# A change to a kernel

A Trainium2 kernel in Tile for eight cores. Each change is traced through the code before it is run; then its result is given, and at the end why.

## The reference

~~~python
import jax, jax.numpy as jnp
from jax import lax
import numpy as np
D_MODEL = 1024
BATCH = 1
SEQ = 1024
DEPTH = 2
P_DIM = 256
N_MIXERS = 2
CONV_WIDTH = 3
M_HEADS = 4
QK_HEAD = D_MODEL // 2 // M_HEADS
V_HEAD = D_MODEL // M_HEADS
QK_DIM = M_HEADS * QK_HEAD
V_DIM = M_HEADS * V_HEAD
MLSTM_IN = 2 * QK_DIM + 2 * V_DIM + 2 * M_HEADS
CHUNK = 64
D_FF = 2816
EPS = 1e-6
N_CONV_LAYERS = (DEPTH + 1) // 2
N_MLSTM_LAYERS = DEPTH // 2
kernel_name = "hybrid_shortconv_mlstm_convglu_sandwich"
def rms_norm(x, g):
    xf = x.astype(jnp.float32)
    y = xf * lax.rsqrt(jnp.mean(xf * xf, axis=-1, keepdims=True) + EPS)
    return (y * g.astype(jnp.float32)).astype(x.dtype)
def causal_dwconv(x, w):
    k = w.shape[0]
    return lax.conv_general_dilated(
        x, w.astype(x.dtype)[:, None, :], window_strides=(1,), padding=((k - 1, 0),),
        dimension_numbers=("NWC", "WIO", "NWC"), feature_group_count=x.shape[-1])
def short_conv_mixer(x, w_in, w_conv, w_out):
    b_gate, c_gate, u = jnp.split(x @ w_in, 3, axis=-1)
    return (b_gate * causal_dwconv(c_gate * u, w_conv)) @ w_out
def mlstm_chunk_step(carry, xs):
    c_state, n_state, m_state = carry
    q, k, v, ig, lf = xs
    b = jnp.cumsum(lf, axis=-1)
    causal = jnp.tril(jnp.ones((CHUNK, CHUNK), dtype=bool))
    log_d = jnp.where(causal, b[..., :, None] - b[..., None, :] + ig[..., None, :], -jnp.inf)
    log_inter = b + m_state[..., None]
    m_row = jnp.maximum(log_inter, jnp.max(log_d, axis=-1))
    w_intra = jnp.exp(log_d - m_row[..., None])
    w_inter = jnp.exp(log_inter - m_row)
    s = jnp.einsum("bhld,bhsd->bhls", q, k) * w_intra
    num = w_inter[..., None] * jnp.einsum("bhld,bhde->bhle", q, c_state) + jnp.einsum("bhls,bhse->bhle", s, v)
    den = w_inter * jnp.einsum("bhld,bhd->bhl", q, n_state) + jnp.sum(s, axis=-1)
    h = num / jnp.maximum(jnp.abs(den), jnp.exp(-m_row))[..., None]
    b_last = b[..., -1]
    log_a = b_last[..., None] - b + ig
    m_new = jnp.maximum(b_last + m_state, jnp.max(log_a, axis=-1))
    decay = jnp.exp(b_last + m_state - m_new)
    w_a = jnp.exp(log_a - m_new[..., None])
    c_new = decay[..., None, None] * c_state + jnp.einsum("bhs,bhsd,bhse->bhde", w_a, k, v)
    n_new = decay[..., None] * n_state + jnp.einsum("bhs,bhsd->bhd", w_a, k)
    return (c_new, n_new, m_new), h
def mlstm_mixer(x, w_in, gate_bias, head_norm, w_out):
    bsz, seq, _ = x.shape
    nc = seq // CHUNK
    q, k, v, o, ig, fg = jnp.split(
        x @ w_in, [QK_DIM, 2 * QK_DIM, 2 * QK_DIM + V_DIM, 2 * QK_DIM + 2 * V_DIM,
                   2 * QK_DIM + 2 * V_DIM + M_HEADS], axis=-1)
    gb = gate_bias.astype(jnp.float32)
    ig = ig.astype(jnp.float32) + gb[:M_HEADS]
    lf = jax.nn.log_sigmoid(fg.astype(jnp.float32) + gb[M_HEADS:])
    def to_chunks(t, dh):
        return t.astype(jnp.float32).reshape(bsz, nc, CHUNK, M_HEADS, dh).transpose(1, 0, 3, 2, 4)
    def gate_chunks(t):
        return t.reshape(bsz, nc, CHUNK, M_HEADS).transpose(1, 0, 3, 2)
    qc = to_chunks(q, QK_HEAD)
    kc = to_chunks(k, QK_HEAD) * (QK_HEAD ** -0.5)
    vc = to_chunks(v, V_HEAD)
    init = (jnp.zeros((bsz, M_HEADS, QK_HEAD, V_HEAD), jnp.float32),
            jnp.zeros((bsz, M_HEADS, QK_HEAD), jnp.float32),
            jnp.zeros((bsz, M_HEADS), jnp.float32))
    _, h = lax.scan(mlstm_chunk_step, init, (qc, kc, vc, gate_chunks(ig), gate_chunks(lf)))
    h = h.transpose(1, 0, 3, 2, 4).reshape(bsz, seq, M_HEADS, V_HEAD)
    h = h * lax.rsqrt(jnp.mean(h * h, axis=-1, keepdims=True) + EPS)
    h = (h.reshape(bsz, seq, V_DIM) * head_norm.astype(jnp.float32)).astype(x.dtype)
    return (h * jax.nn.sigmoid(o)) @ w_out
def conv_glu(x, w_up, w_conv, w_down):
    g, u = jnp.split(x @ w_up, 2, axis=-1)
    return (jax.nn.gelu(causal_dwconv(g, w_conv), approximate=True) * u) @ w_down
def setup_float32(seed: int = 0) -> dict:
    key = jax.random.key(0)
    ks = jax.random.split(key, 24)
    def nrm(k, shape, scale):
        return jax.random.normal(k, shape, jnp.float32) * scale
    def gain(k, shape):
        return 1.0 + 0.05 * jax.random.normal(k, shape, jnp.float32)
    forget_bias = jnp.linspace(3.0, 6.0, M_HEADS, dtype=jnp.float32)
    gate_bias = jnp.concatenate([
        nrm(ks[12], (N_MLSTM_LAYERS, M_HEADS), 0.1),
        forget_bias[None, :] + nrm(ks[13], (N_MLSTM_LAYERS, M_HEADS), 0.1)], axis=-1)
    return {
        "x": nrm(ks[0], (BATCH, SEQ, D_MODEL), 1.0),
        "p": nrm(ks[1], (DEPTH, BATCH, SEQ, P_DIM), 1.0),
        "norm_mix_pre": gain(ks[2], (DEPTH, D_MODEL)),
        "norm_mix_post": gain(ks[3], (DEPTH, D_MODEL)),
        "norm_ffn_pre": gain(ks[4], (DEPTH, D_MODEL)),
        "norm_ffn_post": gain(ks[5], (DEPTH, D_MODEL)),
        "sc_w_in": nrm(ks[6], (N_CONV_LAYERS, D_MODEL, 3 * D_MODEL), D_MODEL ** -0.5),
        "sc_w_conv": nrm(ks[7], (N_CONV_LAYERS, CONV_WIDTH, D_MODEL), CONV_WIDTH ** -0.5),
        "sc_w_out": nrm(ks[8], (N_CONV_LAYERS, D_MODEL, D_MODEL), D_MODEL ** -0.5),
        "ml_w_in": nrm(ks[9], (N_MLSTM_LAYERS, D_MODEL, MLSTM_IN), D_MODEL ** -0.5),
        "ml_gate_bias": gate_bias,
        "ml_head_norm": gain(ks[10], (N_MLSTM_LAYERS, V_DIM)),
        "ml_w_out": nrm(ks[11], (N_MLSTM_LAYERS, V_DIM, D_MODEL), V_DIM ** -0.5),
        "ffn_w_up": nrm(ks[14], (DEPTH, D_MODEL, 2 * D_FF), D_MODEL ** -0.5),
        "ffn_w_conv": nrm(ks[15], (DEPTH, CONV_WIDTH, D_FF), CONV_WIDTH ** -0.5),
        "ffn_w_down": nrm(ks[16], (DEPTH, D_FF, D_MODEL), D_FF ** -0.5),
        "ple_norm_gate": gain(ks[17], (DEPTH, D_MODEL)),
        "ple_w_gate": nrm(ks[18], (DEPTH, D_MODEL, D_MODEL), D_MODEL ** -0.5),
        "ple_w_proj": nrm(ks[19], (DEPTH, P_DIM, D_MODEL), P_DIM ** -0.5),
        "ple_norm_out": gain(ks[20], (DEPTH, D_MODEL)),
    }
def reference_float32(x, p, norm_mix_pre, norm_mix_post, norm_ffn_pre, norm_ffn_post,
              sc_w_in, sc_w_conv, sc_w_out, ml_w_in, ml_gate_bias, ml_head_norm, ml_w_out,
              ffn_w_up, ffn_w_conv, ffn_w_down, ple_norm_gate, ple_w_gate, ple_w_proj, ple_norm_out):
    for i in range(DEPTH):
        j = i // N_MIXERS
        h = rms_norm(x, norm_mix_pre[i])
        if i % N_MIXERS == 0:
            y = short_conv_mixer(h, sc_w_in[j], sc_w_conv[j], sc_w_out[j])
        else:
            y = mlstm_mixer(h, ml_w_in[j], ml_gate_bias[j], ml_head_norm[j], ml_w_out[j])
        x = x + rms_norm(y, norm_mix_post[i])
        y = conv_glu(rms_norm(x, norm_ffn_pre[i]), ffn_w_up[i], ffn_w_conv[i], ffn_w_down[i])
        x = x + rms_norm(y, norm_ffn_post[i])
        gate = jax.nn.sigmoid(rms_norm(x, ple_norm_gate[i]) @ ple_w_gate[i])
        x = x + rms_norm(gate * (p[i] @ ple_w_proj[i]), ple_norm_out[i])
    return x
_drawn_inputs = setup_float32
def setup_float32(seed=0):
    import zlib
    import numpy as np
    out = dict(_drawn_inputs(seed))
    spreads = {}
    factors = {'ple_norm_gate': 3.884}
    for name, (base, spread) in spreads.items():
        noise = np.random.default_rng([zlib.crc32(name.encode()), seed]).standard_normal(out[name].shape)
        drawn = base * np.exp(spread * noise) if base else spread * noise
        out[name] = __import__('jax').numpy.asarray(drawn.astype(out[name].dtype))
    for name, factor in factors.items():
        out[name] = (out[name] * factor).astype(out[name].dtype)
    return out
def setup_inputs():
    return {k: jnp.asarray(v).astype(jnp.bfloat16) for k, v in setup_float32(0).items()}
def reference(**inputs):
    out = reference_float32(**{k: v.astype(jnp.float32) for k, v in inputs.items()})
    return jax.tree.map(lambda v: v.astype(jnp.bfloat16), out)
~~~

## The kernel

This version passes the check below. Parts that the changes do not touch are left out, as marked.

~~~python
import numpy as np
import concourse.bass as bass
from concourse import masks, mybir
from concourse.libnrt import (
    PhysicalAddress,
    get_dma_mask_from_physical,
    logical_to_physical_core_id,
)
from concourse.kernels.custom_comms.operand import DstId, remote_transfer
BF = mybir.dt.bfloat16
F32 = mybir.dt.float32
I32 = mybir.dt.int32
# ... lines 13 to 16 left out
NT = 134
HALO = 6
W = NT // 2
BIG = -1.0e30
NCONST = 32
ENGINES = {mybir.EngineType.PE, mybir.EngineType.Activation, mybir.EngineType.DVE, mybir.EngineType.Pool}
XNS = 2000
def input_shard_spec():
    half = "hbm"
    return {
        "sc_w_conv": (None, None, half),
        "sc_w_out": (None, half, None),
        "ml_head_norm": (None, half),
        "ml_w_out": (None, half, None),
        "ffn_w_conv": (None, None, half),
# ... lines 32 to 48 left out
class Buf:
# ... lines 50 to 53 left out
    def __getitem__(self, key):
        if self.tile is None:
            self.tile = self.make()
        return self.tile[key]
# ... lines 58 to 63 left out
class Graph:
    LAT = {"PE": 150, "ACT": 130, "DVE": 140, "POOL": 130, "SP": 1800}
    def __init__(self):
        self.ops, self.writer, self.readers = [], {}, {}
        self.lead = 0
    TABLES = {"gelu": ("gelu",), "exp": ("exp",), "tanh": ("gelu", "exp"), "softplus": ("softplus",)}
    def op(self, eng, dur, fn, r=(), w=(), lat=None, tab=None):
        return self.any([(eng, dur, fn)], r, w, lat, tab)
    def any(self, choices, r=(), w=(), lat=None, tab=None):
        o = Op(choices, self.LAT[choices[0][0]] if lat is None else lat)
        o.tab = self.TABLES.get(tab)
        o.lead = self.lead
# ... lines 76 to 94 left out
    def order(self):
# ... lines 96 to 100 left out
        for o in self.ops:
            o.rank += o.lead
# ... lines 103 to 108 left out
        while ready:
            best = None
            for o, t in ready.items():
# ... lines 112 to 121 left out
                for eng, dur, fn in o.choices:
# ... lines 123 to 125 left out
                    key = (at // 60 if len(o.choices) == 1 else (at + dur // 4) // 60, -o.rank)
                    if best is None or key < best[0]:
                        best = (key, at, eng, dur, fn, o)
# ... lines 129 to 148 left out
        return sorted(done, key=lambda o: o.start)
    def emit(self, fill):
        end = None
        for o in self.order():
            if o.eng == "PE":
# ... lines 154 to 158 left out
class Kernel:
    def __init__(self, tc, ins, outs, sb, ps):
        self.tc, self.nc, self.ins, self.out = tc, tc.nc, ins, outs[0]
        self.sb, self.ps = sb, ps
        self.flip = 0
        self.loads = []
        self.spreads = {}
    def alt(self):
        self.flip ^= 1
        return self.flip
    def evac(self, out, in_, scale=None):
        if self.alt():
            self.nc.scalar.copy(out=out, in_=in_)
        else:
            self.nc.vector.tensor_copy(out=out, in_=in_)
    def up(self):
        return self.ps.tile([128, 512], F32, name="up", tag="up", bufs=4)
# ... lines 176 to 180 left out
    def pair(self, sends, sem):
        cc = self.cc
        for arm in self.arms():
            r = arm.logical % 8
            e = r % 2
            for to in (1 - e, e):
                d = self.core_of(arm, r - e + to)
                pa = PhysicalAddress.from_phys(d)
                dst, src = sends(e, to)
                cc.remote_dma(
                    dst, src, remote_sem=sem, pid=pa.pnc, routing_id=pa.rid,
# ... lines 192 to 206 left out
        sb = self.sb
# ... lines 208 to 214 left out
    def constants(self):
        nc, sb = self.nc, self.sb
        self.ident = sb.tile([128, 128], BF, name="ident")
        masks.make_identity(nc, self.ident[:])
        self.ident32 = sb.tile([2, 2], F32, name="ident32")
        nc.vector.tensor_copy(out=self.ident32[:], in_=self.ident[0:2, 0:2])
        self.ones_d = sb.tile([128, 128], BF, name="ones_d")
        nc.vector.memset(self.ones_d[:], 1.0 / 1024)
        self.ones_z = sb.tile([128, 128], BF, name="ones_z")
        nc.vector.memset(self.ones_z[:], 1.0 / 4096)
        hi = float(np.frombuffer((np.frombuffer(np.float32(EPS).tobytes(), np.uint32) & 0xFFFF0000).tobytes(), np.float32)[0])
        self.eps_hi = sb.tile([1, 256], BF, name="eps_hi")
        self.eps_lo = sb.tile([1, 256], BF, name="eps_lo")
        for t, v in ((self.eps_hi, hi), (self.eps_lo, EPS - hi)):
            nc.vector.memset(t[:, 0:128], v)
            nc.vector.memset(t[:, 128:256], 1.0)
        self.zeros = sb.tile([128, 512], BF, name="zeros")
        nc.gpsimd.memset(self.zeros[:], 0.0)
        self.ones2 = sb.tile([2, 128], F32, name="ones2")
        nc.vector.memset(self.ones2[:], 1.0)
        self.selneg = sb.tile([2, 2, 128], F32, name="selneg")
        for h in range(2):
            nc.vector.tensor_scalar(
                out=self.selneg[:, h, :], in0=self.ones2[:], scalar1=self.ident32[:, h : h + 1],
                scalar2=-1.0, op0=OP.mult, op1=OP.mult)
        self.negmask = sb.tile([128, 128], BF, name="negmask")
        nc.gpsimd.memset(self.negmask[:], 0.0)
        nc.gpsimd.affine_select(
            out=self.negmask[:], in_=self.negmask[:], pattern=[[1, 128]],
            compare_op=OP.is_ge, fill=BIG, base=0, channel_multiplier=-1)
    def load_small(self):
        nc, sb, ins = self.nc, self.sb, self.ins
        sync = nc.sync
# ... lines 248 to 253 stand in the diff
        halo = nc.s_assert_within(
            sync.snap(p * 256 - ((p + 3) // 4) * 6), 0, 762,
            skip_runtime_bounds_check_because="p is 0 to 3: 0, 250, 506 or 762")
        idx = sync.snap(p * 256 + e * W)
        first = nc.s_assert_within(
            sync.snap(idx - ((idx + 1023) // 1024) * HALO), 0, 829,
            skip_runtime_bounds_check_because="0 on rank 0, else p * 256 + e * 67 - 6")
        xt = self.xt = sb.tile([W, 2, 1024], BF, name="xt", tag="xt")
# ... lines 262 to 268 stand in the diff
        table = nc.inline_tensor(core_constants(), name="core_numbers")
        act = nc.scalar
        apid = act.partition_id()
        self.cn = sb.tile([128, NCONST], F32, name="cn")
        act.dma_start(out=self.cn[:], in_=table[bass.ds(apid, 1), :, :].rearrange("o p c -> (o p) c"))
# ... lines 274 to 312 stand in the diff
        for n, name in enumerate(self.norms):
            for l in range(2):
                i = (n * 2 + l) * 8
                self.gain[name, l] = cols[:, i : i + 8]
        for l in range(2):
# ... lines 318 to 328 stand in the diff
            g.op("DVE", dur, fn, r=[tp], w=["gains"])
    def load_p(self):
        nc, sb, g, sync, pp = self.nc, self.sb, self.g, self.nc.sync, self.ins["p"]
        pt = self.buf([128, 2, 2, 256], BF, "pt", "pt", 1)
# ... lines 333 to 340 stand in the diff
                self.turn_p(l, s, pt, ph)
    def turn_p(self, l, s, pt, ph):
        nc, g = self.nc, self.g
        t = self.pT[l, s] = self.sb.tile([128, 2, NT], BF, name=f"pT{l}{s}")
        tp = self.pbuf([128, 2, NT], BF, "tp", "up", 4)
        def flip():
            for k in range(2):
                nc.tensor.transpose(tp[:, k, HALO:NT], pt[:, l, s, k * 128 : (k + 1) * 128], self.ident[:])
                if s == 0:
                    nc.tensor.transpose(tp[:, k, 0:HALO], ph[:, l, k * 128 : (k + 1) * 128], self.ident[0:6, 0:6])
        g.op("PE", 300, flip, r=[(pt, l), ph], w=[tp])
        self.copy(256, lambda: t[:, :, HALO:NT], lambda: tp[:, :, HALO:NT], [tp], [("pT", l, s, 1)])
        if s == 0:
            g.op("DVE", 90, lambda: nc.vector.tensor_scalar(
                out=t[:, :, 0:HALO], in0=tp[:, :, 0:HALO], scalar1=self.cn[:, 0:1], scalar2=None, op0=OP.mult), r=[tp], w=[("pT", l, s, 0)])
        else:
            g.op("DVE", 90, lambda: nc.vector.tensor_copy(out=t[:, :, 0:HALO], in_=self.pT[l, 0][:, :, 128:NT]), r=[("pT", l, 0, 1)], w=[("pT", l, s, 0)])
    def load_x(self):
        nc, sb, g = self.nc, self.sb, self.g
        self.x = [sb.tile([128, 8, W], BF, name=f"x{s}") for s in range(2)]
        for s in self.leading(0, 1):
            tp = self.pbuf([128, 8, 72], BF, "tp", "up", 4)
            x = self.x[s]
            def flip(s=s, tp=tp):
                for k in range(8):
                    nc.tensor.transpose(tp[:, k, 0:W], self.xt[:, s, k * 128 : (k + 1) * 128], self.ident[0:W, 0:W])
            g.op("PE", 500, flip, r=[("xt", s)], w=[tp])
            g.op("DVE", 340, lambda tp=tp, x=x: nc.vector.tensor_copy(out=x[:], in_=tp[:, :, 0:W]), r=[tp], w=[("x", s)])
            if s == 0:
                g.op("DVE", 100, lambda x=x: nc.vector.tensor_scalar(
                    out=x[:, :, 0:HALO], in0=x[:, :, 0:HALO], scalar1=self.cn[:, 1:2], scalar2=None, op0=OP.mult), r=[("x", s)], w=[("x", s)])
    AHEAD = 6
    def load(self, out, in_):
        d = self.nc.sync.dma_start(out=out, in_=in_)
        if len(self.loads) >= self.AHEAD:
            self.tc.add_manual_dep(
                d.ins, self.loads[-self.AHEAD].ins.name,
                mybir.DependencyInfo(mybir.DependencyClass.Sync, mybir.DependencyReason.DATA), reason="pace")
        self.loads.append(d)
    def load_in(self, w, segs, tag):
        total = sum(n for _, n in segs)
        t = self.buf([128, 8, total], BF, "w_" + tag, "w_" + tag, 1)
        def go():
            at = 0
            for start, n in segs:
                src = w[:, bass.ds(start, n)].rearrange("(k p) c -> p k c", p=128)
                kk = max(1, min(8, 512 // n))
                for k in range(0, 8, kk):
# ... lines 389 to 395 stand in the diff
        e = self.e
        self.wsc = [
            self.load_in(w, [(e * 512 + (1024 * seg + 256 * j), 256) for seg in range(3)], f"in{j}") for j in range(2)
        ]
    def load_out(self, w, nk, tag):
        res = []
        for i in range(2):
            t = self.buf([128, nk, 512], BF, f"w_{tag}{i}", f"w_{tag}{i}", 1)
            def go(i=i, t=t):
                src = w[:, i * 512 : i * 512 + 512].rearrange("(k p) c -> p k c", p=128)
                for k in range(nk):
                    self.load(t[:, k], src[:, k])
            self.g.op("SP", nk * 400, go, w=[t])
            res.append(t)
        return res
    GROUPS = ((0, 3), (3, 3), (6, 3), (9, 2))
    def load_up(self, l):
        w = self.ins["ffn_w_up"][l]
        e = self.e
        self.wup = []
        for g, (c0, n) in enumerate(self.GROUPS):
            self.wup.append(self.load_in(
                w, [(e * 1408 + (c0 * 128 + 2816 * gu), n * 128) for gu in range(2)], f"up{g}"))
    def load_ple(self, l):
        wg, wp = self.ins["ple_w_gate"][l], self.ins["ple_w_proj"][l]
        gate = self.wgate = self.buf([128, 8, 512], BF, "w_gate", "w_gate", 1)
        proj = self.wproj = self.buf([128, 2, 512], BF, "w_proj", "w_proj", 1)
        def go():
            for k in range(8):
                self.load(gate[:, k], wg[k * 128 : k * 128 + 128, :])
        self.g.op("SP", 3200, go, w=[gate])
        self.g.op("SP", 800, lambda: self.load(proj[:], wp.rearrange("(k p) c -> p k c", p=128)), w=[proj])
    def load_ml(self):
        w = self.ins["ml_w_in"][0]
# ... lines 430 to 435 left out
    def pbuf(self, shape, dtype, name, tag, bufs):
        return Buf(self.ps, shape, dtype, name, tag, bufs)
    def upbuf(self):
        return self.pbuf([128, 512], F32, "up", "up", 4)
    def spread(self, key):
        if key not in self.spreads:
            name, _ = key
            t = self.buf([128, 8, W], BF, "g_" + name, "g_" + name, 1)
            self.g.op("POOL", 600, lambda: self.nc.gpsimd.tensor_copy(
                out=t[:], in_=self.gain[key].unsqueeze(2).to_broadcast([128, 8, W])), r=["gains_0" if name == "norm_mix_pre" else "gains"], w=[t])
            self.spreads[key] = t
        return self.spreads[key]
# ... lines 448 to 457 left out
    def warm(self, n):
        t = self.ps.tile([128, 512], F32, name="warm", tag="warm", bufs=1)
        for _ in range(n):
            self.nc.tensor.matmul(t[:], lhsT=self.ident[:], rhs=self.zeros[:], start=True, stop=True)
    def inv_rms(self, sq, ones, name):
        nc, g = self.nc, self.g
        ms = self.pbuf([128, 256], F32, "ms", "ms", 1)
# ... lines 465 to 469 left out
        g.op("PE", 330, mm, r=[(sq, 0), (sq, 1)], w=[ms])
# ... lines 471 to 479 left out
    def squares(self, src, key):
        nc, g = self.nc, self.g
        sq = self.buf([128, 8, W], BF, "sq", "sq", 2)
        for i in range(2):
            a = slice(i * 4, i * 4 + 4)
            act = lambda a=a: nc.scalar.activation(out=sq[:, a], in_=src()[:, a], func=AF.Square)
            dve = lambda a=a: nc.vector.tensor_tensor(out=sq[:, a], in0=src()[:, a], in1=src()[:, a], op=OP.mult)
            g.any([("ACT", 320, act), ("DVE", 210, dve)], r=[key], w=[(sq, i)])
# ... lines 488 to 495 left out
        g.any([("DVE", 350, lambda: nc.vector.tensor_tensor(out=xg[:], in0=x[:], in1=gn[:], op=OP.mult)),
               ("POOL", 1150, lambda: nc.gpsimd.tensor_tensor(out=xg[:], in0=x[:], in1=gn[:], op=OP.mult))], r=[("x", s), gn], w=[xg])
        r = self.inv_rms(sq, self.ones_d, "rpre")
        g.op("DVE", 350, lambda: nc.vector.tensor_tensor(out=xg[:], in0=xg[:], in1=self.bcast(r), op=OP.mult), r=[xg, r], w=[xg])
        g.op("POOL", 350, lambda: self.gather_send(s, xg), r=[xg], w=[("h", s)], lat=self.XLAT)
    XLAT = 2200
    def post(self, s, gain, summed):
# ... lines 503 to 505 left out
        src, key = (lambda: rs[:, 0]), ("rs", s)
        if not summed:
            ys = self.buf([128, 8, W], BF, "ys", "ys", 2)
            g.op("DVE", 350, lambda: nc.vector.tensor_tensor(out=ys[:], in0=rs[:, 0], in1=rs[:, 1], op=OP.add), r=[("rs", s)], w=[ys])
            src, key = (lambda: ys[:]), ys
        sq = self.squares(src, key)
        yg = self.buf([128, 8, W], BF, "yg", "yg", 2)
        g.any([("DVE", 350, lambda: nc.vector.tensor_tensor(out=yg[:], in0=src(), in1=gn[:], op=OP.mult)),
               ("POOL", 1150, lambda: nc.gpsimd.tensor_tensor(out=yg[:], in0=src(), in1=gn[:], op=OP.mult))], r=[key, gn], w=[yg])
        r = self.inv_rms(sq, self.ones_z if summed else self.ones_d, "rpost")
        g.op("DVE", 350, lambda: nc.vector.tensor_tensor(out=yg[:], in0=yg[:], in1=self.bcast(r), op=OP.mult), r=[yg, r], w=[yg])
        g.op("DVE", 350, lambda: nc.vector.tensor_tensor(out=x[:], in0=x[:], in1=yg[:], op=OP.add), r=[yg, ("x", s)], w=[("x", s)])
    def down(self, s, w, act, nk, at, keys=None):
        nc, g = self.nc, self.g
        part = self.buf([128, 2, 8, W], BF, "part", "part", 2)
        keys = keys or [(act, k) for k in range(nk)]
        for m in range(8):
            y = self.pbuf([128, NT], F32, "y", "y", 2)
            def mm(m=m, y=y):
                for k in range(nk):
                    nc.tensor.matmul(
                        y[:], lhsT=w[m // 4][:, k, (m % 4) * 128 : (m % 4 + 1) * 128],
                        rhs=act[:, k, at : at + NT], start=(k == 0), stop=(k == nk - 1))
            g.op("PE", 69 * nk, mm, r=[w[m // 4]] + keys, w=[y])
            out = lambda m=m: part[:, :, m]
            src = lambda y=y: y[:].rearrange("p (e t) -> p e t", e=2)
            g.any([("ACT", 165, lambda o=out, i=src: nc.scalar.copy(out=o(), in_=i())),
                   ("DVE", 205, lambda o=out, i=src: nc.vector.tensor_copy(out=o(), in_=i()))], r=[y], w=[(part, m)])
        g.op("POOL", 350, lambda: self.reduce_send(s, part), r=[(part, m) for m in range(8)], w=[("rs", s)], lat=self.XLAT)
    def sem(self):
        self.nsem += 1
        return self.cc.sems[self.nsem - 1]
    def pad(self, s):
        self.npad += 1
        i = s * 3 + self.npad % 3
        return ("pad", i), self.pads[i]
# ... lines 542 to 548 stand in the diff
        return cv
    def sc_up(self, s, act):
        nc, g, h = self.nc, self.g, self.h[s]
        for j in range(4):
            w = self.wsc[j // 2]
            o = (j % 2) * 128
            up = self.upbuf()
            for i, seg in enumerate((1, 2, 0)):
                def mm(i=i, seg=seg, w=w, o=o, up=up):
                    for k in range(8):
                        nc.tensor.matmul(
                            up[:, i * NT : (i + 1) * NT], lhsT=w[:, k, seg * 256 + o : seg * 256 + o + 128],
                            rhs=h[:, :, k], start=(k == 0), stop=(k == 7))
                g.op("PE", 552, mm, r=[("h", s), w], w=[(up, i)])
            csb = self.buf([128, NT], BF, "csb", "gl", 4)
            g.op("ACT", 165, lambda up=up, csb=csb: nc.scalar.copy(out=csb[:], in_=up[:, 0:NT]), r=[(up, 0)], w=[csb])
            key, cu = self.pad(s)
            g.op("DVE", 210, lambda up=up, csb=csb, cu=cu: nc.vector.tensor_tensor(
                out=cu[:, 2 : NT + 2], in0=up[:, NT : 2 * NT], in1=csb[:], op=OP.mult), r=[(up, 1), csb], w=[key])
            cv = self.conv(cu, key, [self.sconv[:, t, j : j + 1] for t in range(3)])
            g.op("DVE", 210, lambda up=up, cv=cv, j=j: nc.vector.tensor_tensor(
                out=act[:, j, :], in0=up[:, 2 * NT : 3 * NT], in1=cv[:], op=OP.mult), r=[(up, 2), cv], w=[(act, j)])
    def ffn_up(self, s, l, act):
        nc, g, h = self.nc, self.g, self.h[s]
        for j in range(11):
# ... lines 574 to 576 left out
            up = self.upbuf()
            for i in range(2):
                def mm(i=i, w=w, at=i * width + o, up=up):
                    for k in range(8):
                        nc.tensor.matmul(
                            up[:, i * NT : (i + 1) * NT], lhsT=w[:, k, at : at + 128], rhs=h[:, :, k], start=(k == 0), stop=(k == 7))
                g.op("PE", 552, mm, r=[("h", s), w], w=[(up, i)])
            key, gs = self.pad(s)
            g.any([("ACT", 165, lambda up=up, gs=gs: nc.scalar.copy(out=gs[:, 2 : NT + 2], in_=up[:, 0:NT])),
                   ("DVE", 205, lambda up=up, gs=gs: nc.vector.tensor_copy(out=gs[:, 2 : NT + 2], in_=up[:, 0:NT]))], r=[(up, 0)], w=[key])
            cv = self.conv(gs, key, [self.fconv[:, l, t, j : j + 1] for t in range(3)])
            gl = self.buf([128, NT], BF, "gl", "gl", 4)
            g.op("ACT", 165, lambda cv=cv, gl=gl: nc.scalar.activation(out=gl[:], in_=cv[:], func=AF.Gelu_apprx_tanh), r=[cv, ("gelus", l)], w=[gl], tab="gelu")
            g.op("DVE", 210, lambda up=up, gl=gl, j=j: nc.vector.tensor_tensor(
                out=act[:, j], in0=up[:, NT : 2 * NT], in1=gl[:], op=OP.mult), r=[(up, 1), gl], w=[(act, j)])
    def ple(self, s, l):
# ... lines 593 to 596 left out
        for m in range(4):
            up = self.upbuf()
            def mp(m=m, up=up):
                for k in range(2):
                    nc.tensor.matmul(up[:, NT : 2 * NT], lhsT=wproj[:, k, m * 128 : (m + 1) * 128], rhs=self.pT[l, s][:, k], start=(k == 0), stop=(k == 1))
            def mg(m=m, up=up):
                for k in range(8):
                    nc.tensor.matmul(up[:, 0:NT], lhsT=wgate[:, k, m * 128 : (m + 1) * 128], rhs=h[:, :, k], start=(k == 0), stop=(k == 7))
            g.op("PE", 552, mg, r=[("h", s), wgate], w=[(up, 0)])
            g.op("PE", 138, mp, r=[wproj, ("h", s), ("pT", l, s, 0), ("pT", l, s, 1)], w=[(up, 1)])
            th = self.buf([128, NT], BF, "th", "gl", 4)
            g.op("ACT", 165, lambda up=up, th=th: nc.scalar.activation(out=th[:], in_=up[:, 0:NT], func=AF.Tanh, scale=0.5), r=[(up, 0)], w=[th], tab="tanh")
            g.op("DVE", 210, lambda up=up, th=th, m=m: nc.vector.scalar_tensor_tensor(
                out=z[:, :, m], in0=two(th[:]), scalar=1.0, in1=two(up[:, NT : 2 * NT]), op0=OP.add, op1=OP.mult), r=[(up, 1), th], w=[(z, m)])
        g.op("POOL", 350, lambda: self.gate_send(s, z), r=[(z, m) for m in range(4)], w=[("rs", s)], lat=self.XLAT)
    def mlstm_tiles(self):
        T = 256
        sb = self.sb
# ... lines 615 to 620 left out
        self.V = self.buf([128, 2, 2, 257], BF, "V", "pt", 1)
# ... lines 622 to 625 left out
        self.PE_ = self.buf([128, 2, 384], BF, "PE", "PE", 1)
        self.X = self.buf([128, 2, 2, 257], F32, "X", "xt", 1)
    def mlstm_in(self, b):
# ... lines 629 to 632 left out
        cols = slice(c0, c1)
        hm = self.buf([128, 8, 128], BF, "hm", "fact", 2)
        g.op("DVE", 200, lambda: nc.vector.tensor_copy(out=hm[:, :, 0 : W - HALO], in_=h[:, 0, :, HALO:W]), r=[("h", b)], w=[(hm, 0)])
        g.op("DVE", 200, lambda: nc.vector.tensor_copy(out=hm[:, :, W - HALO : 128], in_=h[:, 1]), r=[("h", b)], w=[(hm, 1)])
# ... lines 637 to 641 left out
        for i in (1, 0):
            g.op("PE", 552, lambda i=i: proj(upg[0:2, i * 128 : i * 128 + 128], lambda k: wgt[:, k, i * 2 : i * 2 + 2], lambda k: hm[:, k]), r=H + [wgt], w=[(upg, i)])
        g.op("ACT", 200, lambda: nc.scalar.activation(
            out=graw[:, 1, cols], in_=upg[0:2, 128:256], func=AF.Softplus, scale=-1.0, bias=self.gbias[:, 1:2]),
# ... lines 646 to 650 left out
        before = [("SA", k, 0) for k in range(2)] if b else []
        g.op("DVE", 330, lambda: nc.vector.tensor_tensor_scan(
            out=SA[:, 0, cols], data0=self.onesr[:], data1=graw[:, 1, cols], initial=first(0, 0.0), op0=OP.mult, op1=OP.add),
            r=[("sp", b)] + before[:1], w=[("SA", 0, b)])
        g.op("DVE", 270, lambda: nc.vector.scalar_tensor_tensor(
            out=arow[:, cols], in0=upg[0:2, 0:128], scalar=self.gbias[:, 0:1], in1=SA[:, 0, cols], op0=OP.add, op1=OP.add),
            r=[(upg, 0), ("SA", 0, b)], w=[("a", b)])
        g.op("DVE", 330, lambda: nc.vector.tensor_tensor_scan(
            out=SA[:, 1, cols], data0=self.onesr[:], data1=arow[:, cols], initial=first(1, -3.0e38), op0=OP.mult, op1=OP.max),
            r=[("a", b)] + before[1:], w=[("SA", 1, b)])
        cp = self.pbuf([128, 512], F32, "colp", "up", 4)
        def columns():
            for i, row in enumerate((arow[:, cols], SA[:, 1, cols], SA[:, 0, cols])):
                nc.tensor.matmul(cp[:, i * 2 : i * 2 + 2], lhsT=row, rhs=self.ident32[:], start=True, stop=True)
        g.op("PE", 700, columns, r=[("a", b), ("SA", 0, b), ("SA", 1, b)], w=[cp])
        g.op("DVE", 90, lambda: nc.vector.tensor_copy(out=col[:, b].rearrange("p i h -> p (i h)"), in_=cp[:, 0:6]), r=[cp], w=[("col", b)])
        g.op("PE", 1000, lambda: proj(upk[:, 0:256], lambda k: hm[:, k], lambda k: wkv[:, k, 0:256]), r=H + [wkv], w=[upk])
        g.op("DVE", 340, lambda: nc.vector.tensor_scalar(out=kn[:, b], in0=upk[:, 0:256], scalar1=128.0 ** -0.5, scalar2=None, op0=OP.mult), r=[upk], w=[(kn, b)])
        for i in range(2):
            g.op("PE", 1000, lambda i=i: proj(upv[:, i * 256 : i * 256 + 256], lambda k: hm[:, k], lambda k: wkv[:, k, 256 + i * 256 : 512 + i * 256]), r=H + [wkv], w=[(upv, i)])
            self.copy(256, lambda i=i: V[:, b, i, 0:256], lambda i=i: upv[:, i * 256 : i * 256 + 256], [(upv, i)], [(V, b, i)])
        g.op("POOL", 60, lambda: nc.gpsimd.memset(V[:, b, :, 256:257], 1.0), r=H, w=[(V, b, 2)])
        tp = self.pbuf([128, 256], BF, "tp", "up", 4)
        def flip():
            for i in range(2):
                nc.tensor.transpose(tp[:, i * 128 : i * 128 + 128], kn[:, b, i * 128 : i * 128 + 128], self.ident[:])
        g.op("PE", 140, flip, r=[(kn, b)], w=[tp])
        self.copy(256, lambda: KT[:, :, cols], lambda: tp[:].rearrange("p (h t) -> p h t", h=2), [tp], [(KT, b)])
        for i in range(2):
            g.op("PE", 552, lambda i=i: proj(upq[:, i * 128 : i * 128 + 128], lambda k: wqo[:, k, i * 128 : i * 128 + 128], lambda k: hm[:, k]), r=H + [wqo], w=[(upq, i)])
        self.copy(256, lambda: QT[:, :, cols], lambda: upq[:, 0:256].rearrange("p (h t) -> p h t", h=2), [(upq, 0), (upq, 1)], [(QT, b)])
        for i in range(2):
            g.op("PE", 1000, lambda i=i: proj(upo[:, i * 256 : i * 256 + 256], lambda k: hm[:, k], lambda k: wqo[:, k, 256 + i * 256 : 512 + i * 256]), r=H + [wqo], w=[(upo, i)])
            g.op("ACT", 280, lambda i=i: nc.scalar.activation(
                out=G[:, b, i * 256 : i * 256 + 256], in_=upo[:, i * 256 : i * 256 + 256], func=AF.Tanh, scale=0.5), r=[(upo, i)], w=[(G, b, i)], tab="tanh")
# ... lines 686 to 688 left out
        for i in range(2):
            ap_, sT, X1 = self.upbuf(), self.upbuf(), self.upbuf()
            def gap(i=i, ap_=ap_):
                row = SA[:, 1, cols]
# ... lines 693 to 695 left out
                nc.tensor.matmul(ap_[:, n - 128 : n], lhsT=self.ident[:], rhs=self.negmask[:], start=False, stop=True)
            g.op("PE", 300 + 240 * b, gap, r=[("SA", 1, b)], w=[ap_])
# ... lines 698 to 701 left out
            def scores(i=i, sT=sT):
                for q in range(b + 1):
                    nc.tensor.matmul(sT[:, q * 128 : q * 128 + 128], lhsT=KT[:, i, q * 128 : q * 128 + 128], rhs=QT[:, i, cols], start=True, stop=True)
            keep = [(P, i, b, q) for q in range(b + 1)]
            g.op("PE", 80 * (b + 1), scores, r=[(KT, q) for q in range(b + 1)] + [(QT, b)], w=[sT])
            g.op("DVE", 210 if b == 0 else 340, lambda i=i, sT=sT: nc.vector.tensor_tensor(
                out=P[:, i, at : at + n], in0=sT[:, 0:n], in1=P[:, i, at : at + n], op=OP.mult), r=[sT] + keep, w=keep)
# ... lines 709 to 711 left out
            g.op("PE", 120 * (b + 1), intra, r=keep + [(V, q, j) for q in range(b + 1) for j in (i, 2)], w=[X1])
            self.copy(257, lambda i=i: X[:, b, i], lambda X1=X1: X1[:, 0:257], [X1], [(X, b, i)])
    def copy(self, n, out, src, r, w):
        nc = self.nc
        self.g.any([("ACT", 70 + (n * 5) // 6, lambda: nc.scalar.copy(out=out(), in_=src())),
                    ("DVE", 70 + n * 21 // 20, lambda: nc.vector.tensor_copy(out=out(), in_=src()))], r=r, w=w)
    def mlstm(self):
        nc, sb, g = self.nc, self.sb, self.g
# ... lines 720 to 726 left out
        pay = self.buf([128, 264], F32, "pay", "ph", 1)
# ... lines 728 to 732 left out
        g.op("PE", 150, lambda: nc.tensor.matmul(tot[:, 0:4], lhsT=self.ones2[:], rhs=diag[:].rearrange("p a b -> p (a b)"), start=True, stop=True), r=["diag"], w=[tot])
# ... lines 734 to 740 left out
        for h in range(2):
            S = self.upbuf()
            for b in range(2):
                k_in = lambda b=b, h=h: kn[:, b, h * 128 : h * 128 + 128]
                g.any([("DVE", 165, lambda b=b, h=h, k_in=k_in: nc.vector.tensor_scalar(out=kw[:, b, h], in0=k_in(), scalar1=wcol[:, b, h : h + 1], scalar2=None, op0=OP.mult)),
                       ("ACT", 290, lambda b=b, h=h, k_in=k_in: nc.scalar.activation(out=kw[:, b, h], in_=k_in(), func=AF.Copy, scale=wcol[:, b, h : h + 1]))],
# ... lines 747 to 750 left out
            g.op("PE", 250, state, r=[(kw, b, h) for b in range(2)] + [(V, b, j) for b in range(2) for j in (h, 2)], w=[S])
            self.copy(257, lambda h=h: pay[:, 0:257].bitcast(BF)[:, h * 257 : h * 257 + 257], lambda S=S: S[:, 0:257], [S], [(pay, 2 + h)])
# ... lines 753 to 779 left out
        for h in range(2):
            g.any([("ACT", 420, lambda h=h: nc.scalar.activation(out=C32[:, h], in_=S(0, h), func=AF.Copy, scale=coef[:, h, 0:1])),
                   ("DVE", 330, lambda h=h: nc.vector.tensor_scalar(out=C32[:, h], in0=S(0, h), scalar1=coef[:, h, 0:1], scalar2=None, op0=OP.mult))],
# ... lines 783 to 789 left out
        for h in range(2):
            for b in range(2):
                g.any([("ACT", 420, lambda b=b, h=h: nc.scalar.activation(out=X[:, b, h], in_=X[:, b, h], func=AF.Copy, scale=ws[:, 0, b, h : h + 1])),
                       ("DVE", 330, lambda b=b, h=h: nc.vector.tensor_scalar(out=X[:, b, h], in0=X[:, b, h], scalar1=ws[:, 0, b, h : h + 1], scalar2=None, op0=OP.mult))],
                      r=["ws", (X, b, h)], w=[(X, b, h)])
                X2 = self.upbuf()
                g.op("PE", 130, lambda b=b, h=h, X2=X2: nc.tensor.matmul(
# ... lines 797 to 813 left out
        for b in (1, 0):
            Hn = self.buf([128, 512], BF, "Hn", "ys", 2)
            for h in range(2):
# ... lines 817 to 819 left out
                tp = self.pbuf([128, 2, 128], BF, "tp", "up", 4)
                def flip(b=b, h=h, Hn=Hn, tp=tp):
                    for c in range(2):
                        nc.tensor.transpose(tp[:, c], Hn[:, (h * 2 + c) * 128 : (h * 2 + c + 1) * 128], self.ident[:])
                g.op("PE", 140, flip, r=[(Hn, h)], w=[tp])
                for c in range(2):
                    o = lambda b=b, c=h * 2 + c: H[:, c, HALO + b * 128 : HALO + b * 128 + 128]
                    gn = self.hnorm[:, h * 2 + c : h * 2 + c + 1]
                    g.any([("ACT", 280, lambda o=o, tp=tp, c=c, gn=gn: nc.scalar.activation(out=o(), in_=tp[:, c], func=AF.Copy, scale=gn)),
                           ("DVE", 210, lambda o=o, tp=tp, c=c, gn=gn: nc.vector.tensor_scalar(out=o(), in0=tp[:, c], scalar1=gn, scalar2=None, op0=OP.mult))],
                          r=[tp], w=[(H, b, h * 2 + c)])
# ... lines 831 to 833 left out
        dve(80, lambda: nc.vector.tensor_scalar(out=H[:, :, 0:HALO], in0=self.hhalo[:], scalar1=cn[:, 0:1], scalar2=None, op0=OP.mult), ["hhalo"], [(H, "halo")])
        return H
    def send_state(self, pay):
        cc, sem = self.cc, self.sem()
        for arm in self.arms():
# ... lines 839 to 846 left out
            for q, mask in todo:
# ... lines 848 to 850 left out
                transfers.append(remote_transfer(
                    dst_ids=[DstId(rid=pa.rid, pnc=pa.pnc)], dma_engine_mask=mask, remote_sem=sem.sem,
                    src=pay[:], dst=self.slots[:, j]))
# ... lines 854 to 864 left out
    def finish(self, s):
        nc, g, x = self.nc, self.g, self.x[s]
        o = self.buf([W, 1024], BF, "o", "hh", 2)
        for i, eng in enumerate(("DVE", "ACT")):
            tp = self.pbuf([128, 512], BF, "tp", "up", 4)
            def flip(i=i, tp=tp):
                for c in range(4):
                    nc.tensor.transpose(tp[0:W, c * 128 : (c + 1) * 128], x[:, i * 4 + c], self.ident[:])
            g.op("PE", 280, flip, r=[("x", s)], w=[tp])
            copy = nc.vector.tensor_copy if i == 0 else nc.scalar.copy
            g.op(eng, 480, lambda i=i, tp=tp, copy=copy: copy(out=o[:, i * 512 : i * 512 + 512], in_=tp[0:W, :]), r=[tp], w=[(o, i)])
# ... lines 876 to 890 left out
        for at, c, e, o in ((0, n, 0, HALO), (n, W, 1, 0)):
            for a in range(0, c, 32):
                b = min(c, a + 32)
                self.nc.sync.dma_start(out=out[s, :, at + a : at + b], in_=g[e, :, o + a : o + b])
    def run(self):
        nc, tc, sb = self.nc, self.tc, self.sb
        shared = self.allocate_receive()
        with tc.collective(replica_groups=[list(range(8))], shared_outs=shared, sems=32) as cc:
            self.cc, self.nsem = cc, 0
            self.body()
    def body(self):
        with self.tc.manual_schedule(engines=ENGINES):
            self.layers()
        pid = self.nc.sync.partition_id()
        with self.tc.If(pid < 1):
            for s in (1, 0):
                self.store(s)
    def layers(self):
        nc, sb = self.nc, self.sb
        E, L = 0, 1
        g = self.g = Graph()
        self.constants()
        self.load_small()
        self.pads = [sb.tile([128, NT + 2], BF, name=f"pad{i}") for i in range(6)]
        self.npad = 0
        for t in self.pads:
# ... lines 917 to 924 stand in the diff
        self.load_ple(0)
        self.load_p()
        for s in self.leading(E, L):
            self.pre_norm(s, ("norm_mix_pre", 0))
        for s in self.leading(E, L):
            act = self.buf([128, 4, NT], BF, "scact", "scact", 2)
            self.sc_up(s, act)
            self.down(s, wout, act, 4, 0)
        self.load_ml()
        wout = self.load_out(self.ins["ml_w_out"][0], 4, "out")
        self.mlstm_tiles()
        for s in self.leading(E, L):
            self.mixed(0, s)
            self.ffn(0, s, wdown)
        self.load_up(1)
        wdown = self.load_out(self.ins["ffn_w_down"][1], 11, "down")
        for s in self.leading(E, L):
            self.gated(0, s)
            self.next_layer(s)
        for s in (E, L):
            self.mlstm_in(s)
        self.load_ple(1)
        g.lead = 0
        H = self.mlstm()
        for s in self.leading(L, E):
            ends = [(H, b, c) for b in range(s + 1) for c in range(4)] + ([(H, "halo")] if s == 0 else [])
# ... lines 951 to 959 left out
    def leading(self, first, second):
        self.g.lead = 30000
        yield first
        self.g.lead = 0
# ... lines 964 to 967 left out
    def ffn(self, l, s, wdown):
        act = self.buf([128, 11, NT], BF, "fact", "fact", 2)
# ... lines 970 to 978 left out
def kernel(tc, ins, outs):
    with tc.sbuf_pool(name="sb", bufs=1) as sb, tc.psum_pool(name="ps", bufs=1) as ps:
        Kernel(tc, ins, outs, sb, ps).run()
~~~

## The check

Each version is built for the chip and then run in the instruction-level simulator with its race detector on. The run must end, and the outputs must be finite and agree with the reference within bounds. A version can fail by a data race, a semaphore race, a deadlock, NaN or inf, wrong values, a read of memory that it has not written, or a refusal by the build. The simulator fills memory that was never written with NaN and refuses most reads of bytes that still belong to an earlier tile. Tile gives a tile its slot at its first write; tiles of one tag take their slots in the order in which the code first writes them, while other ready work may be reordered; a deadlock over slots is found when the kernel is built.

## Change 1, to the kernel above

~~~diff
--- before.py
+++ after.py
@@ -248,6 +248,7 @@
         pid = sync.partition_id()
         self.e = sync.snap(pid % 2)
         p = sync.snap(pid // 2)
+        self.e2 = sync.snap(self.e * 2)
         e = self.e
         x, pp = ins["x"], ins["p"]
         start = sync.snap(p * 256)
@@ -262,7 +263,7 @@
         sync.dma_start(out=xt[0:HALO, 0], in_=x[0, bass.ds(first, HALO), :])
         sync.dma_start(out=xt[HALO:W, 0], in_=x[0, bass.ds(idx, W - HALO), :])
         sync.dma_start(out=xt[:, 1], in_=x[0, bass.ds(idx + 128 - HALO, W), :])
-        for key, ns in ((("xt", 0), 2000), (("xt", 1), 2700), ("rows_0", 2500), ("rows", 7000)):
+        for key, ns in ((("xt", 0), 2000), (("xt", 1), 2700), ("rows_0", 2500)):
             self.g.op("INPUT", 0, lambda: None, w=[key], lat=ns)
         self.g.op("SP", 2000, lambda: None).lead = 1000000
         self.start, self.halo = start, halo
@@ -274,39 +275,46 @@
         self.norms = ["norm_mix_post", "norm_ffn_pre", "norm_ffn_post", "ple_norm_gate", "ple_norm_out"]
         self.rows_0 = sb.tile([16, 128], BF, name="rows_0")
         act.dma_start(out=self.rows_0[:], in_=ins["norm_mix_pre"].rearrange("l (c p) -> (l c) p", p=128))
+        self.rows_s = sb.tile([12, 128], BF, name="rows_s")
+        act.dma_start(out=self.rows_s[:], in_=ins["sc_w_conv"][0].rearrange("t (c p) -> (t c) p", p=128))
         ready = sb.tile([2, 2], F32, name="ready")
         act.activation(out=ready[:], in_=self.ident32[:], func=AF.Tanh)
+    def load_rows(self, after):
+        nc, sb, g, ins = self.nc, self.sb, self.g, self.ins
+        sync = nc.sync
         self.rows_a = sb.tile([96, 128], BF, name="rows_a")
-        for n, name in enumerate(self.norms):
-            act.dma_start(out=self.rows_a[n * 16 : n * 16 + 16, :], in_=ins[name].rearrange("l (c p) -> (l c) p", p=128))
-        act.dma_start(out=self.rows_a[80:92, :], in_=ins["sc_w_conv"][0].rearrange("t (c p) -> (t c) p", p=128))
-        act.dma_start(out=self.rows_a[92:96, :], in_=ins["ml_head_norm"][0].rearrange("(c p) -> c p", p=128))
         self.rows_b = sb.tile([66, 128], BF, name="rows_b")
-        act.dma_start(out=self.rows_b[:], in_=ins["ffn_w_conv"].rearrange("l t (c p) -> (l t c) p", p=128))
-        gb = ins["ml_gate_bias"]
-        ae2 = act.snap((apid % 2) * 2)
         self.gbias16 = sb.tile([2, 2], BF, name="gbias16")
-        for i in range(2):
-            act.dma_start(
-                out=self.gbias16[:, i : i + 1],
-                in_=gb[0, bass.ds(ae2 + 4 * i, 2)].rearrange("(a b) -> a b", b=1))
+        def go():
+            for n, name in enumerate(self.norms):
+                sync.dma_start(out=self.rows_a[n * 16 : n * 16 + 16, :], in_=ins[name].rearrange("l (c p) -> (l c) p", p=128))
+            sync.dma_start(out=self.rows_a[80:84, :], in_=ins["ml_head_norm"][0].rearrange("(c p) -> c p", p=128))
+            sync.dma_start(out=self.rows_b[:], in_=ins["ffn_w_conv"].rearrange("l t (c p) -> (l t c) p", p=128))
+            for i in range(2):
+                sync.dma_start(
+                    out=self.gbias16[:, i : i + 1],
+                    in_=ins["ml_gate_bias"][0, bass.ds(self.e2 + 4 * i, 2)].rearrange("(a b) -> a b", b=1))
+        g.op("SP", 4000, go, r=[after], w=["rows"]).lead = 200000
     def prepare_first(self):
         nc, sb, g = self.nc, self.sb, self.g
-        tp = self.pbuf([128, 16], BF, "tp", "up", 4)
-        cols = sb.tile([128, 16], F32, name="cols0")
-        g.op("PE", 60, lambda: nc.tensor.transpose(tp[:], self.rows_0[:], self.ident[0:16, 0:16]), r=["rows_0"], w=[tp])
-        g.op("DVE", 80, lambda: nc.vector.tensor_copy(out=cols[:], in_=tp[:]), r=[tp], w=["gains_0"])
+        tp = self.pbuf([128, 32], BF, "tp", "up", 4)
+        cols = sb.tile([128, 28], F32, name="cols0")
+        def flip():
+            nc.tensor.transpose(tp[:, 0:16], self.rows_0[:], self.ident[0:16, 0:16])
+            nc.tensor.transpose(tp[:, 16:28], self.rows_s[:], self.ident[0:12, 0:12])
+        g.op("PE", 120, flip, r=["rows_0"], w=[tp])
+        g.op("DVE", 80, lambda: nc.vector.tensor_copy(out=cols[:], in_=tp[:, 0:28]), r=[tp], w=["gains_0"])
+        self.sconv = cols[:, 16:28].rearrange("p (t c) -> p t c", c=4)
         self.gain = {("norm_mix_pre", l): cols[:, l * 8 : l * 8 + 8] for l in range(2)}
     def prepare_small(self):
         nc, sb, g = self.nc, self.sb, self.g
         tp = self.pbuf([128, 256], BF, "tp", "up", 4)
         def flip():
-            nc.tensor.transpose(tp[:, 0:96], self.rows_a[:], self.ident[0:96, 0:96])
+            nc.tensor.transpose(tp[:, 0:84], self.rows_a[0:84, :], self.ident[0:84, 0:84])
             nc.tensor.transpose(tp[:, 128:194], self.rows_b[:], self.ident[0:66, 0:66])
         g.op("PE", 120, flip, r=["rows"], w=[tp])
         cols = sb.tile([128, 96], F32, name="cols")
         self.fconv = sb.tile([128, 2, 3, 11], F32, name="fconv")
-        self.sconv = cols[:, 80:92].rearrange("p (t c) -> p t c", c=4)
         self.hnorm = sb.tile([128, 4], F32, name="hnorm")
         self.gbias = sb.tile([2, 2], F32, name="gbias")
         halfg = sb.tile([128, 2, 8], F32, name="halfg")
@@ -318,11 +326,11 @@
             self.gain["ple_half", l] = halfg[:, l]
         copy, scaled = nc.vector.tensor_copy, lambda out, in_, by: nc.vector.tensor_scalar(out=out, in0=in_, scalar1=by, scalar2=None, op0=OP.mult)
         for dur, fn in (
-            (160, lambda: copy(out=cols[:], in_=tp[:, 0:96])),
+            (160, lambda: copy(out=cols[:, 0:84], in_=tp[:, 0:84])),
             (130, lambda: copy(out=self.fconv[:].rearrange("p l t c -> p (l t c)"), in_=tp[:, 128:194])),
             (80, lambda: scaled(halfg[:, 0], self.gain["ple_norm_out", 0], 0.5)),
             (80, lambda: scaled(halfg[:, 1], self.gain["ple_norm_out", 1], 0.5)),
-            (80, lambda: scaled(self.hnorm[:], cols[:, 92:96], 8.0)),
+            (80, lambda: scaled(self.hnorm[:], cols[:, 80:84], 8.0)),
             (80, lambda: copy(out=self.gbias[:, 0:1], in_=self.gbias16[:, 0:1])),
             (80, lambda: scaled(self.gbias[:, 1:2], self.gbias16[:, 1:2], -1.0)),
         ):
@@ -333,8 +341,8 @@
         ph = self.buf([6, 2, 256], BF, "ph", "ph", 1)
         for l in range(2):
             g.op("SP", 400, lambda l=l: sync.dma_start(
-                out=pt[:, l], in_=pp[l, 0, bass.ds(self.start, 256), :].rearrange("(s p) d -> p s d", p=128)), w=[(pt, l)])
-        g.op("SP", 100, lambda: sync.dma_start(out=ph[:], in_=pp[:, 0, bass.ds(self.halo, 6), :].rearrange("l t d -> t l d")), w=[ph])
+                out=pt[:, l], in_=pp[l, 0, bass.ds(self.start, 256), :].rearrange("(s p) d -> p s d", p=128)), r=["rows"], w=[(pt, l)]).lead = 100000
+        g.op("SP", 100, lambda: sync.dma_start(out=ph[:], in_=pp[:, 0, bass.ds(self.halo, 6), :].rearrange("l t d -> t l d")), r=["rows"], w=[ph]).lead = 100000
         self.pT = {}
         for l in range(2):
             for s in range(2):
@@ -389,7 +397,7 @@
                     k2 = min(8, k + kk)
                     self.load(t[:, k:k2, at : at + n], src[:, k:k2])
                 at += n
-        self.g.op("SP", max(100, int(total * 6.2)), go, w=[t])
+        self.g.op("SP", max(100, int(total * 7)), go, w=[t])
         return t
     def load_sc(self):
         w = self.ins["sc_w_in"][0]
@@ -542,7 +550,7 @@
     def conv(self, src, key, w):
         nc, g = self.nc, self.g
         cv = self.buf([128, NT], F32, "cv", "cv", 4)
-        g.op("ACT", 300, lambda: nc.scalar.activation(out=cv[:], in_=src[:, 2 : NT + 2], func=AF.Copy, scale=w[2]), r=[key, "gains"], w=[cv])
+        g.op("ACT", 300, lambda: nc.scalar.activation(out=cv[:], in_=src[:, 2 : NT + 2], func=AF.Copy, scale=w[2]), r=[key, "gains_0"], w=[cv])
         for i in (1, 0):
             g.op("DVE", 270, lambda i=i: nc.vector.scalar_tensor_tensor(
                 out=cv[:], in0=src[:, i : NT + i], scalar=w[i], in1=cv[:], op0=OP.mult, op1=OP.add), r=[key, cv], w=[cv])
@@ -917,8 +925,9 @@
             nc.gpsimd.memset(t[:], 0.0)
         self.load_x()
         self.prepare_first()
+        self.load_sc()
+        self.load_rows(self.wsc[1])
         self.prepare_small()
-        self.load_sc()
         wout = self.load_out(self.ins["sc_w_out"][0], 4, "out")
         self.load_up(0)
         wdown = self.load_out(self.ins["ffn_w_down"][0], 11, "down")
~~~

### Trace

1. The diff in order.
 - `load_small`: adds `self.e2 = sync.snap(self.e * 2)`, one more SP register value.
 - `load_small`: drops the `("rows", 7000)` INPUT op from the graph.
 - `load_small`: adds `rows_s` [12,128] with its DMA on ACT. It moves the DMAs of `rows_a`, `rows_b` and `gbias16` into the new `load_rows`, on SP, as op `w=["rows"]` behind `after`.
 - `prepare_first`: `tp` grows to [128,32] and `cols0` to [128,28], with a second transpose; `sconv` becomes `cols[:, 16:28]`.
 - `prepare_small`: transposes 84 rows instead of 96, and head norm moves to columns 80:84.
 - `load_p`: the three DMAs get `r=["rows"]` and a lead.
 - `load_in`: the modelled duration goes from 6.2 to 7 per column.
 - `conv`: the first op reads key `"gains_0"` instead of `"gains"`.
 - `layers`: `load_sc` and `load_rows(self.wsc[1])` come before `prepare_small`.

2. `e2`. Lines: `self.e = sync.snap(pid % 2)` and `self.e2 = sync.snap(self.e * 2)`. Values: e is 0 or 1, so e2 is 0 or 2. The reads are `bass.ds(self.e2 + 4 * i, 2)`, giving starts 0, 2 for i=0 and 4, 6 for i=1. The last access ends at 8, the length of the bias row (two times M_HEADS). The removed form, `(apid % 2) * 2`, gave the same numbers. The value lives on SP, and the DMAs that use it are issued by `sync`, so value and engine agree. `load_in` takes offsets in `self.e` on the same engine in the same way.

3. `rows_s`. The source `sc_w_conv[0]` is split over its last dim into 512 columns per half, so "(t c) p" gives 3·4 = 12 rows of 128, which fills the tile exactly. ACT issues this DMA in `load_small` program order, before any graph op is emitted. The graph gives it no key of its own: `flip` reads only `"rows_0"`. Can the second transpose run before the data lands? Tile tracks RAW on the tile itself and puts in the DMA wait. The graph only picks the emission order, and the DMA is traced well ahead of `emit`. It closes.

4. `prepare_first` numbers. The first transpose writes tp[:, 0:16] from 16 rows with a 16×16 identity. The second writes tp[:, 16:28] from 12 rows with a 12×12 identity. Both operands start at partition 0 and both are bf16. The second output starts at byte 32, is contiguous and holds an even count of 12. The Trainium skill's PSUM page says that a transpose of 2-byte elements writes pairs as a whole 4-byte word, and that an odd count or a start off a word loses data; 16 and 12 are even with aligned starts. That page also says that such a transpose clears the bank's bits and overwrites, so two in one bank are harmless. The copy reads tp[:, 0:28], all written, into all 28 columns of `cols`. Columns 28:32 of tp are never read.

5. `sconv` layout. Column 16 + t·4 + c holds tap t, chunk c. `self.sconv[:, t, j : j + 1]` with t=0, j=0 is column 16; with t=1, j=2 it is column 22; with t=2, j=3 it is column 27. It is fp32, as before. `prepare_first` sets it before `sc_up` is called.

6. `load_rows`. Writes to `rows_a`: n=0 covers rows 0:16, n=2 covers 32:48, n=4 covers 64:80, then head norm covers 80:84 (512/128 = 4 rows). The reader takes `rows_a[0:84, :]`, so unwritten rows 84:96 stay untouched. `rows_b` gets 2·3·11 = 66 rows, all read. `gbias16` gets its two columns. None of these is a cast or an accumulate, so the SP queue is legal; the DMA page reserves cast and accumulate for GpSimd.

7. `prepare_small`. The transpose output is 84 columns, even, and 128:194 is 66 columns starting at byte 256. `cols[:, 0:84]` is written. The gain slices are `i = (n * 2 + l) * 8`, at most 72, ending at 80. `hnorm` reads `cols[:, 80:84]`. Does anything still read 84:96? `sconv` was the reader of 80:92 and has moved; `hnorm` read 92:96 and has moved. No printed line is left on those columns.

8. Key `"rows"`. The writer was the INPUT op; now it is the SP op made by `load_rows`, called before `prepare_small` and `load_p`, so the readers find a writer when they are built. `g.op(...).lead = ...` needs `op` to return the op, and the retained line `self.g.op("SP", 2000, lambda: None).lead = 1000000` uses that same return. The real DMA must be emitted before the PE flip, or the flip would read an unwritten tile; the edge from `w=["rows"]` to `r=["rows"]` fixes that order.

9. Can waiting on `wsc[1]` make a cycle? `load_in` makes each `t` with `w=[t]`, and its loads need only DRAM and pacing behind older loads. The chain is wsc[1], rows, then the PE flip and p. Nothing in `load_sc` needs gains, p or PE output. SP loads that reuse a tag, such as the second `"out"` pair, wait on readers far downstream, while the rows op has lead 200000 and becomes ready soon after `wsc[1]`. PE may stand at the flip until the rows land, but no DMA of the rows waits on PE. How `order` applies latency on one engine is left out; either reading puts rows among the first weight loads.

10. `load_p`. pt and ph are delayed behind rows. Tag `"pt"` is later taken by V, and `"ph"` by pay. V is written in `mlstm_in`, after `("h", b)` of layer 1, which follows `gated(0, s)`, which itself reads pT of layer 0. The first writes of pt therefore still precede V. pT of layer 1 reads the same pt, and its flips follow `"rows"` like those of layer 0. The slot code is left out, but the order of creation is unchanged.

11. `conv` and `"gains_0"`. For `sc_up` the weights are in `cols0`, written under `"gains_0"`: correct. For `ffn_up` the weights are `self.fconv`, written by a DVE op under `"gains"`. Is a conv of the FFN now free to be emitted before that write, which would read unwritten memory?
 - The conv op reads the pad key, whose writer copies `(up, 0)`.
 - That comes from the PE op with `r=[("h", s), w]`.
 - The FFN's `("h", s)` is written by the gather, which reads xg, written with `r=[("x", s), gn]`.
 - gn is `spread` of `norm_ffn_pre`, whose op reads `"gains"` because only `norm_mix_pre` is mapped to `"gains_0"`.

 So every FFN conv still follows the `"gains"` writers through the data path. The last of the seven is the registered writer, and all seven run on DVE. The DVE taps follow the ACT op through `cv`. This closes by the `r=["gains_0" if name == "norm_mix_pre" else "gains"]` line.

12. Other `"gains"` users without the key. `gbias` and `hnorm` are read in `mlstm_in` and `mlstm`, behind `("h", b)` of layer 1, hence behind the FFN of layer 0. `ple_half` belongs to the post norm, reached through `spread` or after the FFN. All remain ordered.

13. `load_in` with 7 for 6.2 alters only a modelled duration, so only the modelled schedule can move: the emission order, the engines picked for `any` ops and the `warm` fill. Growth in SBUF is 256 bytes for `rows_s` and 48 for `cols0` per partition, before padding. The whole sum cannot be formed from the printed lines, and the growth is small. The ACT warm-up `Tanh` on `ident32` keeps its place.

14. Weighing. The riskiest new access is the FFN's read of `fconv` under the weaker key, closed by the `spread` edge to `"gains"`. Second is the unkeyed `rows_s` read, closed by Tile's tracking of the tile. The indices 16:28, 80:84 and 0:84 agree on both sides. No fault follows from the printed lines; the residual risk lies in the left-out scheduler and slot code. The forecast is a pass.

Verdict before the run: it passes the check (chance of passing: 88 in 100).

### Result

The version passed the check.

## Why change 1 passed

A near version produced NaN or inf:

~~~text
concourse.bass_interp.WorkerFailure: Worker process crashed during simulation: 1 (exit code 1), 2 (exit code 1), 3 (exit code 1), 4 (exit code 1), 5 (exit code 1), 6 (exit code 1), 7 (exit code 1), 8 (exit code 1)
Worker 1 raised bass_rust.NonfiniteError: tp_206 has 10752 nan elements, 100%
(The other workers' errors are in this exception's `raised`, and on stderr.)
~~~

From that version to this one:

~~~diff
--- before.py
+++ after.py
@@ -926,7 +926,7 @@
         self.load_x()
         self.prepare_first()
-        self.prepare_small()
         self.load_sc()
         self.load_rows(self.wsc[1])
+        self.prepare_small()
         wout = self.load_out(self.ins["sc_w_out"][0], 4, "out")
         self.load_up(0)
~~~

The easiest place to break is the order of calls in `layers`: `self.load_rows(self.wsc[1])` stands before `self.prepare_small()`. The change removes `("rows", 7000)` from the INPUT ops, so the only writer of `"rows"` is now the op that `load_rows` creates with `w=["rows"]`. The flip in `prepare_small` declares `r=["rows"]` and gets its edge from a writer that is already registered. The body that registers edges is left out; the near run bears this reading out.

The near version calls `prepare_small` first. Its flip is then created when `"rows"` has no writer, so the graph may emit it before the loads. Tile orders a read only behind writes already traced, so the transposes take `rows_a` unwritten, and the simulator's fill of NaN comes through. The message fits: `tp_206 has 10752 nan elements, 100%`, and 128 × 84 = 10752, the size of the output `tp[:, 0:84]` of the first transpose. No name error arises, because `self.rows_a` is looked up only when `flip` runs, after `load_rows` has made the tile.

The rule comes from the one moved line and the message: in this graph a reader that needs its writer's data, and that no other edge holds behind that writer, must be created after its writer. `load_sc` also has to precede `load_rows`, since `after` is `self.wsc[1]`.

The trace in hindsight. The forecast was right. Step 8 decided it: it notes that `load_rows` is "called before `prepare_small` and `load_p`, so the readers find a writer", and names the unwritten read that would follow otherwise, which is the near version's failure. The last step ranked the `fconv` read as riskiest and did not list the call order, though step 8 had closed it. Steps 8 and 11 rest on left-out lines for how the graph records writers, step 9 for `order`, step 10 for the slot code. The pass settles for the simulator the doubts about cycles, about the `"pt"` and `"ph"` slots and about space. Timing on a chip is not run.

To carry over. When a load moves from program order into an op of a hand-built dependency graph, check that the op that writes the key is created before every op that reads it, because a reader with no registered writer may be emitted ahead of the load.
